# A change to a kernel

A Trainium2 kernel in Tile. Each change is traced through the code before it is run; then its result is given, and at the end why.

## The inputs

From the reference program:

~~~python
D_MODEL = 2048
BATCH = 1
SEQ = 256
DEPTH = 1
HEAD_DIM = 128
ATTN_GROUPS = ((128, 1), (512, 4), (2048, 16))
HEADS_PER_GROUP = 4
N_ATTN_HEADS = HEADS_PER_GROUP * len(ATTN_GROUPS)
ATTN_WIDTH = N_ATTN_HEADS * HEAD_DIM
ATTN_OUT_WIDTH = HEADS_PER_GROUP * HEAD_DIM
ROPE_THETA = 10000.0
POOL_WINDOWS = (2, 4, 8, 16)
POOL_GROUP_DIM = D_MODEL // 8
POOL_WIDTH = len(POOL_WINDOWS) * POOL_GROUP_DIM
N_MEM = 256
MEM_HEADS = 4
MEM_HEAD_DIM = D_MODEL // 8
MEM_WIDTH = MEM_HEADS * MEM_HEAD_DIM
N_BRANCHES = 3
IN_COLS = POOL_WIDTH + 3 * ATTN_WIDTH + MEM_WIDTH + N_BRANCHES * D_MODEL
D_FF = 5632
EPS = 1e-6
NEG = -1e30
kernel_name = "hybrid_gated_pool_dilated_mem_encoder"
_drawn_inputs = setup_inputs
def setup_inputs(seed: int = 0) -> dict:
    key = jax.random.key(seed)
    ks = iter(jax.random.split(key, 32))
    L = DEPTH
    def w(shape, fan_in):
        return jax.random.normal(next(ks), shape, jnp.float32) * fan_in ** -0.5
    def gain(shape):
        return 1.0 + 0.02 * jax.random.normal(next(ks), shape, jnp.float32)
    return {
        "x": jax.random.normal(next(ks), (BATCH, SEQ, D_MODEL), jnp.float32),
        "mem": jax.random.normal(next(ks), (BATCH, N_MEM, D_MODEL), jnp.float32),
        "positions": jnp.broadcast_to(jnp.arange(SEQ, dtype=jnp.int32), (BATCH, SEQ)),
        "ffn1_norm": gain((L, D_MODEL)),
        "ffn1_w_gate": w((L, D_MODEL, D_FF), D_MODEL),
        "ffn1_w_up": w((L, D_MODEL, D_FF), D_MODEL),
        "ffn1_w_down": w((L, D_FF, D_MODEL), D_FF),
        "mix_norm": gain((L, D_MODEL)),
        "w_in": w((L, D_MODEL, IN_COLS), D_MODEL),
        "b_gate": 0.01 * jax.random.normal(next(ks), (L, N_BRANCHES * D_MODEL), jnp.float32),
        "pool_w": w((L, len(POOL_WINDOWS), POOL_GROUP_DIM, POOL_GROUP_DIM), POOL_GROUP_DIM),
        "pool_scale": gain((L, POOL_WIDTH)),
        "mem_norm": gain((L, D_MODEL)),
        "w_mem_kv": w((L, D_MODEL, 2 * MEM_WIDTH), D_MODEL),
        "w_up_pool": w((L, POOL_WIDTH, D_MODEL), POOL_WIDTH),
        "w_up_attn": w((L, ATTN_OUT_WIDTH, D_MODEL), ATTN_OUT_WIDTH),
        "w_up_mem": w((L, MEM_WIDTH, D_MODEL), MEM_WIDTH),
        "w_out": w((L, D_MODEL, D_MODEL), D_MODEL),
        "ffn2_norm": gain((L, D_MODEL)),
        "ffn2_w_gate": w((L, D_MODEL, D_FF), D_MODEL),
        "ffn2_w_up": w((L, D_MODEL, D_FF), D_MODEL),
        "ffn2_w_down": w((L, D_FF, D_MODEL), D_FF),
        "final_norm": gain((D_MODEL,)),
    }
def setup_inputs(seed=0):
    import zlib
    import numpy as np
    out = dict(_drawn_inputs(seed))
    spreads = {}
    factors = {'ffn1_norm': 6.409,
     'mix_norm': 5.801,
     'b_gate': 35.837,
     'pool_scale': 20.088,
     'mem_norm': 35.058,
     'ffn2_norm': 25.261,
     'final_norm': 21.102}
    for name, (base, spread) in spreads.items():
        noise = np.random.default_rng([zlib.crc32(name.encode()), seed]).standard_normal(out[name].shape)
        drawn = base * np.exp(spread * noise) if base else spread * noise
        out[name] = __import__('jax').numpy.asarray(drawn.astype(out[name].dtype))
    for name, factor in factors.items():
        out[name] = (out[name] * factor).astype(out[name].dtype)
    return out
~~~

## The kernel

This version passes the check below. Parts that the changes do not touch are left out, as marked.

~~~python
from contextlib import ExitStack
import numpy as np
import concourse.bass as bass
import concourse.tile as tile
from concourse import mybir
from concourse._compat import with_exitstack
F32 = mybir.dt.float32
F32R = mybir.dt.float32r
BF16 = mybir.dt.bfloat16
I32 = mybir.dt.int32
AF = mybir.ActivationFunctionType
ALU = mybir.AluOpType
AX = mybir.AxisListType
P = 128
S = 256
T = S // P
D = 2048
KB = D // P
DFF = 5632
CW = 512
NCH = D // CW
EPS = 1e-6
NEG = -1e30
HEADS = 4
GROUPS = ((128, 1), (512, 4), (2048, 16))
WINDOWS = (2, 4, 8, 16)
POOLW = 1024
ATTNW = 1536
MEMW = 1024
C_Q = POOLW
C_K = C_Q + ATTNW
C_V = C_K + ATTNW
C_M = C_V + ATTNW
C_G = C_M + MEMW
# ... lines 35 to 42 stand in the diff
        314159265358979323846264338327950288419716939937510582097494459230781640628620899,
        10 ** 80,
    )
    rest = 1 / (2 * pi)
    parts = []
    for bits in (14, 26, 38, 50, 62):
        n = int(rest * 2 ** bits)
        parts.append(float(n) / 2.0 ** bits)
        rest -= Fraction(n, 2 ** bits)
    return parts
@with_exitstack
def tile_encoder_layer(ctx: ExitStack, tc: tile.TileContext, a: dict, out: bass.AP):
    nc = tc.nc
    sb = ctx.enter_context(tc.tile_pool(name="sb", bufs=1))
    ps = ctx.enter_context(tc.tile_pool(name="ps", bufs=1, space=bass.MemoryType.PSUM))
    count = [0]
    def nm(s):
# ... lines 60 to 66 stand in the diff
        return sb.tile(shape, dtype, tag="tmp", bufs=4, name=nm(name))
    def half_tmp(shape, dtype, name):
# ... lines 69 to 78 stand in the diff
            nc.vector.tensor_sub(lo, src, hi.bitcast(F32))
# ... lines 80 to 102 stand in the diff
        later.extend((f, soon) for f in work)
    def pop(ticks):
        due = max([k + 1 for k, (_, soon) in enumerate(later) if soon], default=0)
        n = max(-(-due // ticks), -(-len(later) // SPREAD))
        for _ in range(min(n, len(later))):
            later.pop(0)[0]()
# ... lines 109 to 120 stand in the diff
            order += [[(kb + k, t) for t in range(T)] for k in range(4)]
        if last:
            tail = sum(order[-6:], [])
            order = order[:-6] + [[x for x in tail if x[1] == t] for t in range(T)]
        W = {}
# ... lines 126 to 165 stand in the diff
        def piece(i):
            for j in range(4):
                nc.vector.transpose(to[32 * j : 32 * j + 32, :, :, i], frm[32 * i : 32 * i + 32, :, :, j])
        return [lambda i=i: piece(i) for i in range(4)]
    def transposed(src, gain=None):
        L = lslot()
        pending.add(id(L))
        y = tmp([P, 4, S], "turned")
        def split_piece(half):
            r = slice(2 * half, 2 * half + 2)
            if gain is None:
                split(L[:, 0, r], L[:, 1, r], y[:, r])
            else:
                for j in range(2 * half, 2 * half + 2):
                    split(L[:, 0, j], L[:, 1, j], y[:, j], gain[:, j : j + 1])
            if half:
                pending.discard(id(L))
        queue(*turn_pieces(y, src))
# ... lines 184 to 190 stand in the diff
    def rstd_of(ssq, nt=T, r=None):
        if r is None:
            r = rstd_tile(nt)
        v, q = small([P, nt]), small([P, nt])
        nc.vector.reduce_sum(v, ssq, axis=AX.X)
        nc.vector.tensor_scalar(v, v, 1.0 / D, EPS, op0=ALU.mult, op1=ALU.add)
        nc.scalar.activation(q, v, AF.Sqrt)
        nc.vector.reciprocal(r, q)
        nc.vector.tensor_mul(q, r, r)
        nc.vector.tensor_mul(q, q, v)
        nc.vector.tensor_scalar(q, q, -0.5, 1.5, op0=ALU.mult, op1=ALU.add)
        nc.vector.tensor_mul(r, r, q)
        return r
    def late_rstd(ssq):
        r = rstd_tile()
        queue(lambda: rstd_of(ssq, r=r))
# ... lines 207 to 271 stand in the diff
        freq = tmp([P, H], "freq")
        pos_i = sb.tile([P, T], I32, name="pos_i")
        pos = small([P, T], "pos")
        work = slot([P, 14, T * H], F32, "angle")
        hi_r = slot([P, T * H], F32R, "hi_r")
        whole = slot([P, 10, T * H], F32, "whole")
# ... lines 278 to 284 stand in the diff
            nc.vector.tensor_copy(pos, pos_i)
            for t in range(T):
                nc.vector.tensor_scalar(ang[:, t * H : (t + 1) * H], freq, pos[:, t : t + 1], None, op0=ALU.mult)
            nc.vector.tensor_copy(hi_r, ang)
            nc.vector.tensor_copy(hi, hi_r.bitcast(F32))
            nc.vector.tensor_sub(lo, ang, hi)
            for i, part in enumerate(turn_parts()):
                nc.vector.tensor_scalar(work[:, i], lo, part, None, op0=ALU.mult)
                nc.vector.tensor_scalar(work[:, 5 + i], hi, part, None, op0=ALU.mult)
        def within(m):
            nc.vector.tensor_scalar(whole, prod, m, -m, op0=ALU.add, op1=ALU.add)
            nc.vector.tensor_sub(prod, prod, whole)
        def wrap(x):
            nc.vector.tensor_scalar(whole[:, 0], x, ROUND, -ROUND, op0=ALU.add, op1=ALU.add)
            nc.vector.tensor_sub(x, x, whole[:, 0])
        def total():
            nc.vector.tensor_add(acc, work[:, 4], work[:, 9])
            wrap(acc)
            for i in (3, 8, 2, 7, 1, 6, 0, 5):
                nc.vector.tensor_add(acc, acc, work[:, i])
                wrap(acc)
        def tables():
            quarter = ang
            nc.vector.tensor_scalar_add(quarter, acc, 0.25)
            wrap(quarter)
            scale = float(np.float32(2 * np.pi))
            for t in range(T):
                c, s = quarter[:, t * H : (t + 1) * H], acc[:, t * H : (t + 1) * H]
                nc.scalar.activation(rope[:, t, 0, :H], c, AF.Sin, scale=scale)
                nc.scalar.activation(rope[:, t, 0, H:], c, AF.Sin, scale=scale)
                nc.scalar.activation(rope[:, t, 1, :H], s, AF.Sin, scale=-scale)
                nc.scalar.activation(rope[:, t, 1, H:], s, AF.Sin, scale=scale)
        return [load, angles, lambda: within(ROUND_FAR), lambda: within(ROUND), total, tables]
    mem_lhs_in = []
    mem_rstd = []
    def mem_pieces():
        ssq = ssq_tile()
        def squares(t):
            mt = slot([P, D], F32, "mem")
            nc.sync.dma_start(out=mt, in_=a["mem"][t * P : (t + 1) * P, :])
            for n in range(NCH):
                sumsq(ssq, t, n, mt[:, n * CW : (n + 1) * CW])
            if t == T - 1:
                mem_rstd.append(rstd_of(ssq))
        def operand(n):
            L = lslot()
            for f in chunk_lhs(L, a["memT"], n, g_mem):
# ... lines 332 to 347 stand in the diff
        src = X[:, :, n * CW : (n + 1) * CW]
# ... lines 349 to 355 stand in the diff
    )
    rstd2 = late_rstd(ssq2)
    def scaled_copy(dst, acc, r):
        def copy(t):
            nc.scalar.activation(dst[:, t], acc[t], AF.Copy, scale=r[:, t : t + 1])
        queue(*(lambda t=t: copy(t) for t in range(T)), soon=True)
    def scaled_split(dst, acc, r):
        def part(t):
            split(dst[:, 0, t], dst[:, 1, t], acc[t], r[:, t : t + 1])
        queue(*(lambda t=t: part(t) for t in range(T)), soon=True)
    w_in = a["w_in"]
    mem_lhs = [lslot() for _ in range(2)]
    THREE = ((1, 0), (0, 0), (0, 1))
    def mem_head(qT, kT, v, h):
        state = {}
        def scores():
            b = bank([P, T, S])
# ... lines 373 to 381 left out
            scale = 256 ** -0.5
            nc.vector.reduce_max(mx, b, axis=AX.X)
            nc.vector.tensor_scalar(mx, mx, -scale, None, op0=ALU.mult)
            p = half_tmp([P, T, S], F32, "pm")
            for t in range(T):
                nc.scalar.activation(
                    p[:, t], b[:, t], AF.Exp, bias=mx[:, t : t + 1], scale=scale, accum_out=den[:, t : t + 1]
                )
            nc.vector.reciprocal(den, den)
            for t in range(T):
                nc.vector.tensor_scalar(p[:, t], p[:, t], den[:, t : t + 1], None, op0=ALU.mult)
            state["p"] = p
        def turn(i):
            if i == 0:
                state["y"] = half_tmp([P, 2, S], F32, "pmT")
                state["turn"] = turn_pieces(state["y"], state["p"])
            state["turn"][i]()
        def values(L):
            y = state["y"]
            pT = tmp([P, 2, 2, S], "pTs", F32R)
            split(pT[:, 0], pT[:, 1], y)
            b = bank([P, 2, S])
# ... lines 404 to 412 left out
            split(L[:, 0, j : j + 2], L[:, 1, j : j + 2], b)
        return scores, turn, values
    for n in range(2):
        acc = gemm(mem_lhs_in, a["w_mem_kv"], 0, n * CW)
        s = tmp([P, T, CW], "km")
        scaled_copy(s, acc, mem_rstd[0])
        kT = transposed(s)
        acc = gemm(mem_lhs_in, a["w_mem_kv"], 0, MEMW + n * CW)
        v = slot([P, 2, T, CW], F32R, "vm")
        scaled_split(v, acc, mem_rstd[0])
        acc = gemm(lhs_mix, w_in, 0, C_M + n * CW)
        s = tmp([P, T, CW], "qm")
        scaled_copy(s, acc, rstd2)
        qT = transposed(s)
        pending.add(id(mem_lhs[n]))
        heads = [mem_head(qT, kT, v, h) for h in range(2)]
        turns = [[lambda i=i, turn=turn: turn(i) for i in range(4)] for _, turn, _ in heads]
        values = [lambda values=values, n=n: values(mem_lhs[n]) for _, _, values in heads]
        queue(heads[0][0])
        queue(*turns[0])
        queue(heads[1][0], values[0])
        queue(*turns[1])
        queue(values[1])
        queue(lambda n=n: pending.discard(id(mem_lhs[n])))
    band = slot([P, 4, T, S], F32R, "band")
    band_f = slot([P, 4, T, S], F32, "band_f")
    nc.sync.dma_start(out=band_f, in_=a["band"])
    def convert_band(g):
        nc.scalar.activation(band[:, g : g + 2], band_f[:, g : g + 2], AF.Copy)
    queue(*(lambda g=g: convert_band(g) for g in (0, 2)))
    pool_lhs = [lslot(), lslot()]
    def pooling(n, u):
        inv = tmp([P, 2, S], "inv")
        nc.sync.dma_start(out=inv, in_=a["inv_count"][:, 2 * n : 2 * n + 2, :])
        pw_f = tmp([P, 4, S], "pool_w")
# ... lines 448 to 450 left out
        pw = lslot()
        split(pw[:, 0], pw[:, 1], pw_f)
        pooled = lslot()
        for g in range(2):
            b = bank([P, 2, S])
            for cb in range(2):
                c = (2 * g + cb) * P
                for kb in range(T):
                    for part in (1, 0):
                        nc.tensor.matmul(
                            b[:, cb], u[:, part, kb, c : c + P], band[:, 2 * n + g, kb],
                            start=kb == 0 and part == 1, stop=kb == T - 1 and part == 0,
                        )
            m = tmp([P, 2, S], "mean")
            nc.vector.tensor_mul(m, b, inv[:, g].unsqueeze(1).to_broadcast([P, 2, S]))
            r = slice(2 * g, 2 * g + 2)
            split(pooled[:, 0, r], pooled[:, 1, r], m)
        L = pool_lhs[n]
        for g in range(2):
            b = bank([P, 2, S])
            for db in range(2):
                for cb in range(2):
                    j = 2 * g + cb
                    c = slice(db * P, (db + 1) * P)
# ... lines 475 to 479 left out
            for db in range(2):
                j = 2 * g + db
                s = pool_scale[:, 4 * n + j : 4 * n + j + 1]
                split(L[:, 0, j], L[:, 1, j], b[:, db], s)
    for n in range(2):
        pending.add(id(pool_lhs[n]))
        acc = gemm(lhs_mix, w_in, 0, n * CW)
        u = slot([P, 2, T, CW], F32R, "u")
        scaled_split(u, acc, rstd2)
        queue(lambda n=n, u=u: pooling(n, u))
        queue(lambda n=n: pending.discard(id(pool_lhs[n])))
    merged = [slot([P, T, 2 * CW], F32, "merged") for _ in range(2)]
# ... lines 492 to 498 stand in the diff
        acc = gemm(lhs_mix, w_in, 0, C_G + i * D + n * CW)
        g = tmp([P, T, CW], "gate")
        def gate(t, acc=acc):
            nc.vector.scalar_tensor_tensor(
                g[:, t], acc[t], rstd2[:, t : t + 1], bg, op0=ALU.mult, op1=ALU.add
            )
            nc.scalar.activation(g[:, t], g[:, t], AF.Sigmoid)
        queue(*(lambda t=t: gate(t) for t in range(T)), soon=True)
        if beside is not None:
            queue(beside)
        y = gemm(lhs, w_up, 0, n * CW)
        m = merged_chunk(n)
        def merge(t):
            if first:
                nc.vector.tensor_mul(m[:, t], y[t], g[:, t])
            else:
                nc.vector.tensor_mul(g[:, t], y[t], g[:, t])
                nc.vector.tensor_add(m[:, t], m[:, t], g[:, t])
        queue(*(lambda t=t: merge(t) for t in range(T)), soon=True)
    for n in range(NCH):
        gated(0, n, pool_lhs, a["w_up_pool"], True)
    def scale_rope():
        for t in range(T):
            nc.vector.tensor_scalar(rope[:, t], rope[:, t], rstd2[:, t : t + 1], None, op0=ALU.mult)
    queue(scale_rope)
    qkT = [slot([P, 2, HEADS, S], F32, "qkT") for _ in GROUPS]
    v01 = slot([P, 2, T, CW], F32, "v01")
    values = [v01[:, 0], v01[:, 1], slot([P, T, CW], F32, "v2")]
    for g in range(3):
        for sel, c0 in enumerate((C_Q, C_K)):
            acc = gemm(lhs_mix, w_in, 0, c0 + g * CW)
            r = tmp([P, T, CW], "rot")
            s = tmp([P, T, CW], "swap")
            def rotate(t, acc=acc, r=r, s=s):
                src = acc[t].rearrange("p (h d) -> p h d", h=HEADS)
                rt = r[:, t].rearrange("p (h d) -> p h d", h=HEADS)
                st = s[:, t].rearrange("p (h d) -> p h d", h=HEADS)
                cos, sin = rope[:, t, 0], rope[:, t, 1]
                nc.vector.tensor_mul(rt, src, cos.unsqueeze(1).to_broadcast([P, HEADS, P]))
                nc.vector.tensor_mul(
                    st[:, :, :H], src[:, :, H:], sin[:, :H].unsqueeze(1).to_broadcast([P, HEADS, H])
                )
                nc.vector.tensor_mul(
                    st[:, :, H:], src[:, :, :H], sin[:, H:].unsqueeze(1).to_broadcast([P, HEADS, H])
                )
                nc.vector.tensor_add(r[:, t], r[:, t], s[:, t])
            queue(*(lambda t=t, f=rotate: f(t) for t in range(T)), soon=True)
            queue(*turn_pieces(qkT[g][:, sel], r))
# ... lines 547 to 552 stand in the diff
            b = bank([P, 2 * S])
            blk = slice(t * P, (t + 1) * P)
            nc.tensor.matmul(b[:, :S], qkT[0][:, 0, h, blk], qkT[0][:, 1, h], start=True, stop=True)
            for g in (1, 2):
                c = S + (g - 1) * P
                nc.tensor.matmul(
                    b[:, c : c + P], qkT[g][:, 0, h, blk], qkT[g][:, 1, h, blk], start=True, stop=True
                )
            nc.vector.tensor_add(p[:, t], b, mask[:, t])
        mx, den = small([P, T]), small([P, T])
        scale = 128 ** -0.5
        nc.vector.reduce_max(mx, p, axis=AX.X)
        nc.vector.tensor_scalar(mx, mx, -scale, None, op0=ALU.mult)
        for t in range(T):
            nc.scalar.activation(
                p[:, t], p[:, t], AF.Exp, bias=mx[:, t : t + 1], scale=scale, accum_out=den[:, t : t + 1]
            )
        nc.vector.reciprocal(den, den)
        for t in range(T):
            nc.vector.tensor_scalar(p[:, t], p[:, t], den[:, t : t + 1], None, op0=ALU.mult)
        state["pT"] = tmp([P, 4, S], "pT")
        state["turn"] = turn_pieces(state["pT"], p)
    def mix_values(h, pT):
        b = bank([P, S])
        cols = slice(h * P, (h + 1) * P)
        for mb in range(T):
            nc.tensor.matmul(b, values[0][:, mb, cols], pT[:, mb], start=mb == 0, stop=False)
        for g in (1, 2):
            for t in range(T):
                blk = slice(t * P, (t + 1) * P)
                nc.tensor.matmul(
                    b[:, blk], values[g][:, t, cols], pT[:, 1 + g, blk], start=False, stop=g == 2 and t == T - 1
                )
        split(attn_lhs[0][:, 0, h], attn_lhs[0][:, 1, h], b)
    for n in range(NCH):
        state = {}
        queue(lambda h=n, state=state: scores(h, state))
        queue(*(lambda i=i, state=state: state["turn"][i]() for i in range(4)))
        gated(2, n, mem_lhs, a["w_up_mem"], False, lambda h=n, state=state: mix_values(h, state["pT"]))
    pending.add(id(attn_lhs[0]))
    queue(lambda: pending.discard(id(attn_lhs[0])))
    merged_lhs = []
# ... lines 595 to 601 stand in the diff
        xs = X[:, :, n * CW : (n + 1) * CW]
        def residual(t, n=n, acc=acc, xs=xs):
# ... lines 604 to 618 stand in the diff
            nc.scalar.activation(one, ssq4[:, 0, :1], AF.Sqrt)
        if n == NCH - 1:
            r = rstd_of(ssq4[:, t : t + 1], 1)
            rows = slice(t * P, (t + 1) * P)
            for c0, c1, c2 in ((0, 640, 1024), (1024, 1664, 2048)):
                nc.vector.tensor_scalar(XG[t][:, c0:c1], XG[t][:, c0:c1], r, None, op0=ALU.mult)
                nc.scalar.activation(XG[t][:, c1:c2], XG[t][:, c1:c2], AF.Copy, scale=r)
                (nc.scalar if c0 else nc.sync).dma_start(out=out[rows, c0:c2], in_=XG[t][:, c0:c2])
    ffn(lhs3, [rstd3], a["ffn2_w_gate"], a["ffn2_w_up"], a["ffn2_w_down"], after2)
    flush()
# ... lines 629 to 632 left out
def _token_order():
    r = np.arange(16).reshape(4, 4).T.reshape(-1)
    return (r[:, None] + 16 * np.arange(S // 16)).reshape(-1)
def _constants():
    i = _token_order()
    blocks = i.reshape(T, P)
    near = np.abs(blocks[:, :, None] - i) <= GROUPS[0][0] // 2
    apart = blocks[:, :, None] - blocks[:, None, :]
    keep = np.concatenate([near] + [apart % dil == 0 for _, dil in GROUPS[1:]], axis=2)
    mask = np.where(keep, 0.0, NEG).astype(np.float32).transpose(1, 0, 2)
    bands, counts = [], []
    for w in WINDOWS:
        lo, hi = np.clip(i - w // 2, 0, S), np.clip(i + w // 2 + 1, 0, S)
        inside = (i[:, None] >= lo) & (i[:, None] < hi)
        bands.append(inside - (hi - lo) * np.eye(S))
        counts.append(hi - lo)
    band = np.stack(bands).astype(np.float32).reshape(4, T, P, S).transpose(2, 0, 1, 3)
    inv = np.float32(1) / np.stack(counts).astype(np.float32)
    freq = np.float32(10000.0) ** (-np.arange(64, dtype=np.float32) / np.float32(64))
    return {
        "mask": mask,
        "band": band,
        "inv_count": np.broadcast_to(inv, (P, 4, S)),
        "freq": np.broadcast_to(freq.astype(np.float32), (P, 64)),
    }
def kernel(**inputs):
    import concourse.bacc as _bacc
    from concourse.bass_utils import run_bass_kernel_spmd as _run
    i = {k: np.asarray(v) for k, v in inputs.items()}
    order = _token_order()
    x = i["x"][0][order]
    def columns(v):
        return v.reshape(-1, P).T
    def blocks(v):
        return v.reshape(S, KB, P).transpose(2, 1, 0)
    def tiles(w):
        k, n = w.shape
        w = w.reshape(k // CW, 4, P, n // CW, CW).transpose(3, 0, 2, 1, 4)
        return w.reshape(n // CW, k // CW, P, 4 * CW)
    arrays = {
        "x": x,
        "xT": blocks(x),
        "mem": i["mem"][0],
        "memT": blocks(i["mem"][0]),
        "positions": i["positions"][0][order].reshape(T, P).T,
# ... lines 678 to 680 left out
        "final_norm": i["final_norm"].reshape(1, D),
    }
    for k in _MATRICES:
        arrays[k] = tiles(i[k][0])
# ... lines 685 to 687 left out
    arrays = {f"in_{k}": np.ascontiguousarray(v) for k, v in arrays.items()}
    nc = _bacc.Bacc("TRN2", target_bir_lowering=False, num_devices=1)
    args = {
        k[3:]: nc.dram_tensor(k, v.shape, mybir.dt.from_np(v.dtype), kind="ExternalInput").ap()
# ... lines 692 to 700 left out
~~~

## The check

Each version is built for the chip and then run in the instruction-level simulator with its race detector on. The run must end, and the outputs must be finite and agree with the reference within bounds. A version can fail by a data race, a semaphore race, a deadlock, NaN or inf, wrong values, a read of memory that it has not written, or a refusal by the build. The simulator fills memory that was never written with NaN and refuses most reads of bytes that still belong to an earlier tile. Tile gives a tile its slot at its first write; tiles of one tag take their slots in the order in which the code first writes them, while other ready work may be reordered; a deadlock over slots is found when the kernel is built.

## Change 1, to the kernel above

~~~diff
--- before.py
+++ after.py
@@ -35,8 +35,11 @@
 ROUND = 1.5 * 2.0 ** 23
 ROUND_FAR = 1.5 * 2.0 ** 33
 WARM = 9
-SPREAD = 16
-QUARTERS = {1: (0,), 2: (1,), 3: (2, 3)}
+SPREAD = 32
+SEVEN = (0, 2, 5)
+OPENING = (1, 0, 3, 2, 4, 5, 6, 7)
+QUARTERS = {3: (0,), 2: (1,), 4: (2,), 5: (3,)}
+PARTS = ((0, 2), (2, 5), (5, 8), (8, 11))
 def turn_parts():
     from fractions import Fraction
     pi = Fraction(
@@ -60,7 +63,7 @@
         count[0] += 1
         return f"{s}{count[0]}"
     def slot(shape, dtype=F32, name="slot"):
-        return sb.tile(shape, dtype, tag="slot", bufs=13, name=nm(name))
+        return sb.tile(shape, dtype, tag="slot", bufs=14, name=nm(name))
     def lslot():
         return slot([P, 2, 4, S], F32R, "lhs")
     def tmp(shape, name="tmp", dtype=F32):
@@ -69,10 +72,15 @@
         return sb.tile(shape, dtype, tag="half", bufs=2, name=nm(name))
     def small(shape, name="sm"):
         return sb.tile(shape, F32, tag="small", bufs=10, name=nm(name))
-    def acc_tile():
-        return ps.tile([P, T, CW], F32, tag="acc", bufs=2, name=nm("acc"))
-    def bank(shape):
-        return ps.tile(shape, F32, tag="bank", bufs=4, name=nm("bank"))
+    def psum(i, shape, name="bank"):
+        return ps.tile(shape, F32, tag=f"p{i}", bufs=1, name=nm(name))
+    turn = {"acc": 0, "bank": 0}
+    def acc_banks(sets=((0, 1), (2, 3))):
+        turn["acc"] += 1
+        return [psum(i, [P, CW], "acc") for i in sets[turn["acc"] % len(sets)]]
+    def bank(shape, among=(4, 5, 6, 7)):
+        turn["bank"] += 1
+        return psum(among[turn["bank"] % len(among)], shape)
     def split(hi, lo, src, scale=None):
         if scale is None:
             nc.scalar.activation(hi, src, AF.Copy)
@@ -80,23 +88,44 @@
         else:
             nc.scalar.activation(hi, src, AF.Copy, scale=scale)
             nc.vector.scalar_tensor_tensor(lo, src, scale, hi.bitcast(F32), op0=ALU.mult, op1=ALU.subtract)
-    def weights(w, row, col, piece=4, beside=()):
+    def operands():
+        return [sb.tile([P, 4, CW], F32R, tag=tag, bufs=2, name=nm(tag)) for tag in ("wh", "wl")]
+    def weights(w, row, col):
         wf = sb.tile([P, 4, CW], F32, tag="wf", bufs=3, name=nm("wf"))
-        block = w[col // CW, row // CW].rearrange("p (k c) -> p k c", k=4)
+        nc.sync.dma_start(out=wf, in_=w[col // CW, row // CW].rearrange("p (k c) -> p k c", k=4))
+        wh, wl = operands()
+        for r in (slice(0, 2), slice(2, 4)):
+            split(wh[:, r], wl[:, r], wf[:, r])
+        return wh, wl
+    def pair_weights(w, cols, j, seven, piece=2, beside=()):
+        wf = sb.tile([P, 4, CW], F32, tag="wf", bufs=3, name=nm("wf"))
         beside = list(beside)
-        halves = [
-            [sb.tile([P, 2, CW], F32R, tag=tag, bufs=4, name=nm(tag)) for tag in ("wh", "wl")] for _ in range(2)
-        ]
-        for k in range(0, 4, piece):
-            if beside:
-                beside.pop(0)()
-            nc.sync.dma_start(out=wf[:, k : k + piece], in_=block[:, k : k + piece])
-            step = min(piece, 2)
-            for j in range(k, k + piece, step):
-                wh, wl = halves[j // 2]
-                r = slice(j % 2, j % 2 + step)
-                split(wh[:, r], wl[:, r], wf[:, j : j + step])
-        return halves
+        wh, wl = operands()
+        raw = 3 if seven else 4
+        for n in range(2):
+            block = w[n][cols[n] // CW, j // 2].rearrange("p (k c) -> p k c", k=4)
+            for k in range(0, 2, piece):
+                if beside:
+                    beside.pop(0)()
+                r = slice(2 * n + k, 2 * n + k + piece)
+                nc.sync.dma_start(out=wf[:, r], in_=block[:, 2 * (j % 2) + k : 2 * (j % 2) + k + piece])
+                if piece < 2:
+                    split(wh[:, r], wl[:, r], wf[:, r])
+        if not seven:
+            if piece == 2:
+                for r in (slice(0, 2), slice(2, 4)):
+                    split(wh[:, r], wl[:, r], wf[:, r])
+            return wh, wl
+        sums = slot([P, 4, CW], F32, "sums")
+        nc.vector.tensor_add(sums[:, 0:2], wf[:, 1:3], wf[:, 3:4].to_broadcast([P, 2, CW]))
+        nc.vector.tensor_add(sums[:, 2], sums[:, 0], wf[:, 2])
+        nc.vector.tensor_add(sums[:, 3], sums[:, 2], wf[:, 0])
+        th, tl = slot([P, 4, CW], F32R, "sumsh"), slot([P, 4, CW], F32R, "sumsl")
+        for r in (slice(0, 2), slice(2, 4)):
+            nc.scalar.activation(th[:, r], sums[:, r], AF.Copy)
+        nc.vector.tensor_sub(tl, sums, th.bitcast(F32))
+        split(wh[:, :3], wl[:, :3], wf[:, :3])
+        return wh, wl, th, tl
     later = []
     pending = set()
     def queue(*work, soon=False):
@@ -109,12 +138,8 @@
     def flush():
         while later:
             later.pop(0)[0]()
-    def gemm(lhs, w, row, col, before=None, piece=None, last=False):
-        if last:
-            parts = [bank([P, CW]) for _ in range(T)]
-        else:
-            acc = acc_tile()
-            parts = [acc[:, t] for t in range(T)]
+    def gemm(lhs, w, row, col, last=False, sets=((0, 1), (2, 3))):
+        parts = acc_banks(sets)
         n = 4 * len(lhs)
         order = []
         for kb in range(0, n, 4):
@@ -126,40 +151,176 @@
         for pairs in order:
             for kb, t in pairs:
                 if kb // 4 not in W:
-                    beside = before(kb // 4) if before is not None else ()
-                    W[kb // 4] = weights(w, row + kb * P, col, piece(kb // 4) if piece else 4, beside or ())
+                    W[kb // 4] = weights(w, row + kb * P, col)
                 L = lhs[kb // 4]
                 if t == 0 and kb % 4 == 0 and id(L) in pending:
                     flush()
-                if t == 0 and kb % 2 == 0 and kb:
-                    pop((n - kb) // 2)
-                wh, wl = W[kb // 4][kb // 2 % 2]
-                hi = L[:, 0, kb % 4, t * P : (t + 1) * P]
-                lo = L[:, 1, kb % 4, t * P : (t + 1) * P]
-                nc.tensor.matmul(parts[t], lo, wh[:, kb % 2], start=kb == 0, stop=False)
-                nc.tensor.matmul(parts[t], hi, wh[:, kb % 2], start=False, stop=False)
-                nc.tensor.matmul(parts[t], hi, wl[:, kb % 2], start=False, stop=kb == n - 1)
+                if t == 0 and kb:
+                    pop(n - kb)
+                wh, wl = W[kb // 4]
+                k = kb % 4
+                hi = L[:, 0, k, t * P : (t + 1) * P]
+                lo = L[:, 1, k, t * P : (t + 1) * P]
+                nc.tensor.matmul(parts[t], lo, wh[:, k], start=kb == 0, stop=False)
+                nc.tensor.matmul(parts[t], hi, wh[:, k], start=False, stop=False)
+                nc.tensor.matmul(parts[t], hi, wl[:, k], start=False, stop=kb == n - 1)
         return parts
+    SEVEN_PRODUCTS = {
+        "q1": (2, 0, 1), "q6": (6, 1, 2), "q7": (5, 1, 1), "q5": (4, 1, 0), "q2": (0, 0, 0), "q4": (1, 1, 3), "q3": (7, 0, 2),
+    }
+    EIGHT_PRODUCTS = {"q2": (0, 0), "q4": (1, 0), "q3": (0, 1), "q8": (1, 1)}
+    BANK = {"q1": 0, "q6": 1, "q7": 2, "q5": 3, "q2": 4, "q4": 5, "q3": 6, "q8": 7}
+    def pair_gemm(lhs, w, cols, order, out, after_seven=(), before=None, pieces=None):
+        Q = {}
+        def product(q, lhsh, lhsl, wh, wl, first, final):
+            if q not in Q:
+                Q[q] = psum(BANK[q], [P, CW], q)
+            nc.tensor.matmul(Q[q], lhsl, wh, start=first, stop=False)
+            nc.tensor.matmul(Q[q], lhsh, wh, start=False, stop=False)
+            nc.tensor.matmul(Q[q], lhsh, wl, start=False, stop=final)
+        def steps(j, W, uses, total):
+            kind, L = lhs[j]
+            if kind:
+                for q, (i, sums, b) in SEVEN_PRODUCTS.items():
+                    uses[q] += 1
+                    yield q, (L[:, 0, i], L[:, 1, i], W[2 * sums][:, b], W[2 * sums + 1][:, b]), uses[q] == 1, uses[q] == total[q]
+            else:
+                tile, half = L
+                for q, (t, n) in EIGHT_PRODUCTS.items():
+                    for k in range(2):
+                        uses[q] += 1
+                        tok = slice(t * P, (t + 1) * P)
+                        b = 2 * n + k
+                        yield q, (
+                            tile[:, 0, 2 * half + k, tok], tile[:, 1, 2 * half + k, tok], W[0][:, b], W[1][:, b]
+                        ), uses[q] == 1, uses[q] == total[q]
+        sevens = [j for j in order if lhs[j][0]]
+        total = {q: 0 for q in BANK}
+        for j in order:
+            if lhs[j][0]:
+                for q in SEVEN_PRODUCTS:
+                    total[q] += 1
+            else:
+                for q in EIGHT_PRODUCTS:
+                    total[q] += 2
+        uses = {q: 0 for q in BANK}
+        left = sum(7 if lhs[j][0] else 8 for j in order)
+        for j in order:
+            if id(lhs[j]) in pending:
+                flush()
+            beside = before(j) if before is not None else ()
+            W = pair_weights(w, cols, j, lhs[j][0], pieces(j) if pieces else 2, beside or ())
+            for i, (q, ops, first, final) in enumerate(steps(j, W, uses, total)):
+                product(q, *ops, first, final)
+                left -= 1
+                if final:
+                    finish(q, Q, out)
+                if left:
+                    pop(left)
+            if j == sevens[-1]:
+                queue(*after_seven, soon=True)
+    def finish(q, Q, out):
+        (c11, c21), (c12, c22) = [[out[n][:, t] for t in range(T)] for n in range(2)]
+        if q == "q1":
+            nc.scalar.activation(c11, Q["q1"], AF.Copy)
+        elif q == "q6":
+            Q["v"] = half_tmp([P, CW], F32, "v")
+            nc.vector.tensor_sub(Q["v"], Q["q6"], c11)
+        elif q == "q7":
+            nc.vector.tensor_sub(c21, Q["q7"], Q["v"])
+        elif q == "q5":
+            nc.vector.tensor_add(c12, Q["q5"], Q["v"])
+            nc.vector.tensor_sub(c22, Q["q5"], c21)
+        else:
+            c = {"q2": c11, "q4": c21, "q3": c12, "q8": c22}[q]
+            nc.vector.tensor_add(c, Q[q], c)
     one = sb.tile([P, 1], F32, name="one")
     nc.vector.memset(one, 1.0)
     nc.scalar.activation(one, one, AF.Copy)
     idle_in = slot([P, CW], BF16, "idle")
     nc.vector.memset(idle_in, 0.0)
-    idle_out = bank([P, CW])
+    idle_out = psum(7, [P, CW], "idle")
     for _ in range(WARM):
         nc.tensor.matmul(idle_out, idle_in[:, :P], idle_in, start=True, stop=True)
     gains = sb.tile([P, 4 * KB + 8], F32, name="gains")
     nc.sync.dma_start(out=gains, in_=a["gains"])
     g_ffn1, g_mix, g_mem, g_ffn2 = (gains[:, i * KB : (i + 1) * KB] for i in range(4))
     pool_scale = gains[:, 4 * KB :]
+    ident = sb.tile([P, P], F32, name="ident")
+    nc.gpsimd.memset(ident, 1.0)
+    nc.gpsimd.affine_select(
+        out=ident, in_=ident, pattern=[[-1, P]], base=0, channel_multiplier=1, compare_op=ALU.is_equal, fill=0.0
+    )
     X = sb.tile([P, T, D], F32, name="X")
-    def chunk_lhs(L, src, n, gain, piece=4):
+    def chunk_lhs(L, src, n, gain):
         xt = tmp([P, 4, S], "xt")
-        def part(j):
-            nc.sync.dma_start(out=xt[:, j : j + piece], in_=src[:, 4 * n + j : 4 * n + j + piece, :])
-            for k in range(j, j + piece):
+        def part():
+            nc.sync.dma_start(out=xt, in_=src[:, 4 * n : 4 * n + 4, :])
+            for k in range(4):
                 split(L[:, 0, k], L[:, 1, k], xt[:, k], gain[:, 4 * n + k : 4 * n + k + 1])
-        return [lambda j=j: part(j) for j in range(0, 4, piece)]
+        return [part]
+    def pair_tiles():
+        kept, tiles = [], []
+        for j in range(KB // 2):
+            if j in SEVEN:
+                tiles.append((True, slot([P, 2, 8, P], F32R, "seven")))
+            else:
+                if len(kept) % 2 == 0:
+                    shared = lslot()
+                kept.append(j)
+                tiles.append((False, (shared, (len(kept) - 1) % 2)))
+        return tiles
+    def fill_pair(place, src, gain):
+        seven, L = place
+        if not seven:
+            tile, half = L
+            def part(k):
+                j = 2 * half + k
+                split(tile[:, 0, j], tile[:, 1, j], src()[:, k], gain[:, k : k + 1])
+            return [lambda k=k: part(k) for k in range(2)]
+        F = tmp([P, 8, P], "blocks")
+        def own(k):
+            nc.scalar.activation(
+                F[:, 2 * k : 2 * k + 2], src()[:, k].rearrange("p (t c) -> p t c", t=T), AF.Copy, scale=gain[:, k : k + 1]
+            )
+        def sums():
+            nc.vector.tensor_sub(F[:, 4], F[:, 3], F[:, 1])
+            nc.vector.tensor_sub(F[:, 5], F[:, 2], F[:, 3])
+            nc.vector.tensor_sub(F[:, 6], F[:, 2], F[:, 4])
+            nc.vector.tensor_sub(F[:, 7], F[:, 0], F[:, 6])
+        def parts():
+            split(L[:, 0], L[:, 1], F)
+        return [lambda: own(0), lambda: own(1), sums, parts]
+    def turn_steps(src, half, among, then):
+        state = {}
+        def one(k, t):
+            if not state:
+                state["b"] = bank([P, 2, S], among)
+            c = (2 * half + k) * P
+            nc.tensor.transpose(state["b"][:, k, t * P : (t + 1) * P], src[:, t, c : c + P], ident)
+        return [lambda k=k, t=t: one(k, t) for k in range(2) for t in range(T)] + then(lambda: state["b"])
+    def turned_lhs(src, among, gain=None):
+        L = lslot()
+        pending.add(id(L))
+        def then(half):
+            def part(b, k=slice(0, 2)):
+                r = slice(2 * half + k.start, 2 * half + k.stop)
+                split(L[:, 0, r], L[:, 1, r], b()[:, k], None if gain is None else gain[:, r])
+                if half and k.stop == 2:
+                    pending.discard(id(L))
+            if gain is None:
+                return lambda b: [lambda: part(b)]
+            return lambda b: [lambda k=k: part(b, slice(k, k + 1)) for k in range(2)]
+        return L, [f for half in range(2) for f in turn_steps(src, half, among, then(half))]
+    def turned_pairs(places, n, src, among, gain):
+        pieces = []
+        for half in range(2):
+            place = places[2 * n + half]
+            pending.add(id(place))
+            g = gain[:, 2 * half : 2 * half + 2]
+            pieces += turn_steps(src, half, among, lambda b, place=place, g=g: fill_pair(place, b, g))
+            pieces.append(lambda place=place: pending.discard(id(place)))
+        return pieces
     def turn_pieces(dst, src):
         to = dst.rearrange("p k (t i c) -> p t k i c", t=T, c=32)
         frm = src.rearrange("p t (k j c) -> p t k j c", j=4, c=32)
@@ -184,7 +345,7 @@
         queue(*(lambda half=half: split_piece(half) for half in range(2)))
         return L
     def sumsq(ssq, t, n, src):
-        junk = sb.tile([P, CW], BF16, tag="junk", bufs=1, name=nm("junk"))
+        junk = half_tmp([P, CW], BF16, "junk")
         nc.scalar.activation(junk, src, AF.Square, accum_out=ssq[:, t, n : n + 1])
     def rstd_tile(nt=T):
         return sb.tile([P, nt], F32, tag="rstd", bufs=4, name=nm("rstd"))
@@ -207,65 +368,64 @@
         return r
     def ssq_tile():
         return sb.tile([P, T, NCH], F32, tag="ssq", bufs=2, name=nm("ssq"))
-    lhs1 = [lslot() for _ in range(NCH)]
+    lhs1 = pair_tiles()
     ssq1 = ssq_tile()
     rstd1 = []
-    def load_x(n):
-        return chunk_lhs(lhs1[n], a["xT"], n, g_ffn1, 1 if n == 0 else 2)
-    def load_rows(k, then):
-        quarters = QUARTERS.get(k, ())
-        for q in quarters:
+    def load_x(j):
+        xt = half_tmp([P, 2, S], F32, "xt")
+        step = 1 if j == OPENING[0] else 2
+        fill = fill_pair(lhs1[j], lambda: xt, g_ffn1[:, 2 * j : 2 * j + 2])
+        def part(k):
+            nc.sync.dma_start(out=xt[:, k : k + step], in_=a["xT"][:, 2 * j + k : 2 * j + k + step, :])
+            for f in fill[k : k + step] if step == 1 else fill:
+                f()
+        def rows(q):
             t, half = q // 2, slice((q % 2) * D // 2, (q % 2 + 1) * D // 2)
             nc.sync.dma_start(out=X[:, t, half], in_=a["x"][t * P : (t + 1) * P, half])
-            def squares(q=q, t=t):
+            def squares():
                 for n in (2 * (q % 2), 2 * (q % 2) + 1):
                     sumsq(ssq1, t, n, X[:, t, n * CW : (n + 1) * CW])
             queue(squares)
-        if QUARTERS[3][-1] in quarters:
-            queue(lambda: rstd1.append(rstd_of(ssq1)))
-            queue(*then, soon=True)
+        pieces = [lambda k=k: part(k) for k in range(0, 2, step)]
+        return pieces + [lambda q=q: rows(q) for q in QUARTERS.get(j, ())]
     def ffn(lhs, rstd, w_gate, w_up, w_down, after_chunk, operand=None, first=None, side=()):
-        side = list(side)
-        done = 0
-        for part, chunks in enumerate(((0, 6), (6, 11))):
+        for part, chunks in enumerate(PARTS):
             hT = []
+            turns = []
             for c in range(*chunks):
                 opening = c == 0 and first is not None
-                kw = dict(before=first, piece=lambda k: 1 if k == 0 else 2) if opening else {}
-                gate = gemm(lhs, w_gate, 0, c * CW, **kw)
-                s = tmp([P, T, CW], "silu")
-                def silu(t, s=s, gate=gate):
-                    nc.scalar.activation(s[:, t], gate[t], AF.Silu, scale=rstd[0][:, t : t + 1])
-                after = [lambda t=t, f=silu: f(t) for t in range(T)]
-                if not opening:
-                    queue(*after, soon=True)
-                if side:
-                    queue(side.pop(0))
-                up = gemm(lhs, w_up, 0, c * CW, before=(lambda k: load_rows(k, after)) if opening else None)
-                def product(t, s=s, up=up):
+                kw = dict(before=first, pieces=lambda j: 1 if j == OPENING[0] else 2) if opening else {}
+                g, u = tmp([P, T, CW], "gate"), tmp([P, T, CW], "up")
+                order = OPENING if opening else range(KB // 2)
+                pair_gemm(lhs, (w_gate, w_up), (c * CW, c * CW), order, (g, u), turns, **kw)
+                if opening:
+                    queue(lambda: rstd.append(rstd_of(ssq1)), soon=True)
+                def silu(t, g=g):
+                    nc.scalar.activation(g[:, t], g[:, t], AF.Silu, scale=rstd[0][:, t : t + 1])
+                def product(t, g=g, u=u):
                     nc.vector.scalar_tensor_tensor(
-                        s[:, t], up[t], rstd[0][:, t : t + 1], s[:, t], op0=ALU.mult, op1=ALU.mult
+                        u[:, t], u[:, t], rstd[0][:, t : t + 1], g[:, t], op0=ALU.mult, op1=ALU.mult
                     )
-                queue(*(lambda t=t, f=product: f(t) for t in range(T)), soon=True)
-                hT.append(transposed(s))
-                if side:
-                    queue(side.pop(0))
+                queue(*(lambda t=t, f=f: f(t) for t in range(T) for f in (silu, product)), soon=True)
+                L, turns = turned_lhs(u, (0, 1) if c + 1 < chunks[1] else (4, 5))
+                hT.append(L)
+            queue(*turns)
+            pieces = list(side[part]) if side else []
             for n in range(NCH):
-                last = part == 1 and n == NCH - 1 and first is None
-                acc = gemm(hT, w_down, done * CW, n * CW, last=last)
-                def residual(t, n=n, acc=acc, part=part):
+                final = part == len(PARTS) - 1
+                acc = gemm(
+                    hT, w_down, chunks[0] * CW, n * CW, last=final and n == NCH - 1 and first is None, sets=((0, 1), (2, 3))
+                )
+                def residual(t, n=n, acc=acc, final=final):
                     xs = X[:, t, n * CW : (n + 1) * CW]
                     nc.vector.scalar_tensor_tensor(xs, acc[t], 0.5, xs, op0=ALU.mult, op1=ALU.add)
-                    if part == 1:
+                    if final:
                         after_chunk(n, t)
                 queue(*(lambda t=t, f=residual: f(t) for t in range(T)), soon=True)
-                if part == 1 and operand is not None:
+                if final and operand is not None:
                     operand(n)
-                if side:
-                    queue(side.pop(0))
-            done = chunks[1]
-        assert not side
-    mask = sb.tile([P, T, 2 * S], F32, name="mask")
+                for _ in range(-(-len(pieces) // (NCH - n))):
+                    queue(pieces.pop(0))
     rope = sb.tile([P, T, 2, P], F32, name="rope")
     H = 64
     def rope_pieces():
@@ -278,7 +438,6 @@
         ang, hi, lo, acc = work[:, 10], work[:, 11], work[:, 12], work[:, 13]
         prod = work[:, :10]
         def load():
-            nc.sync.dma_start(out=mask, in_=a["mask"])
             nc.sync.dma_start(out=freq, in_=a["freq"])
             nc.sync.dma_start(out=pos_i, in_=a["positions"])
         def angles():
@@ -332,16 +491,9 @@
                 f()
             mem_lhs_in.append(L)
         return [lambda t=t: squares(t) for t in range(T)], [lambda n=n: operand(n) for n in range(NCH)]
-    def idle():
-        pass
     def side_work():
         mem_ssq, mem_ops = mem_pieces()
-        pieces = rope_pieces()
-        pieces = [idle] + pieces + [idle] + mem_ssq
-        pieces += [idle] * (12 + NCH - len(pieces)) + [idle, idle]
-        for f in mem_ops:
-            pieces += [f, idle]
-        return pieces
+        return [rope_pieces(), mem_ssq, [], mem_ops]
     lhs_mix = []
     ssq2 = ssq_tile()
     def after1(n, t):
@@ -349,7 +501,9 @@
         sumsq(ssq2, t, n, src[:, t])
     def operand1(n):
         src = X[:, :, n * CW : (n + 1) * CW]
-        lhs_mix.append(transposed(src, g_mix[:, 4 * n : 4 * n + 4]))
+        L, pieces = turned_lhs(src, (4, 5, 6, 7), g_mix[:, 4 * n : 4 * n + 4])
+        lhs_mix.append(L)
+        queue(*pieces)
     ffn(
         lhs1, rstd1, a["ffn1_w_gate"], a["ffn1_w_up"], a["ffn1_w_down"], after1,
         operand1, first=load_x, side=side_work(),
@@ -492,7 +646,7 @@
     def merged_chunk(n):
         return merged[n // 2][:, :, (n % 2) * CW : (n % 2 + 1) * CW]
     def gated(i, n, lhs, w_up, first, beside=None):
-        bg = sb.tile([P, CW], F32, tag="bg", bufs=2, name=nm("bg"))
+        bg = half_tmp([P, CW], F32, "bg")
         nc.sync.dma_start(
             out=bg, in_=a["b_gate"][:, i * D + n * CW : i * D + (n + 1) * CW].partition_broadcast(P)
         )
@@ -547,6 +701,8 @@
         acc = gemm(lhs_mix, w_in, 0, C_V + g * CW)
         scaled_copy(values[g], acc, rstd2)
     attn_lhs = [lslot()]
+    mask = slot([P, T, 2 * S], F32, "mask")
+    nc.sync.dma_start(out=mask, in_=a["mask"])
     def scores(h, state):
         p = tmp([P, T, 2 * S], "p")
         for t in range(T):
@@ -595,7 +751,7 @@
     for n in range(NCH):
         gated(1, n, attn_lhs, a["w_up_attn"], False)
         merged_lhs.append(transposed(merged_chunk(n)))
-    lhs3 = []
+    lhs3 = pair_tiles()
     ssq3 = ssq_tile()
     for n in range(NCH):
         acc = gemm(merged_lhs, a["w_out"], 0, n * CW)
@@ -604,15 +760,18 @@
             nc.vector.tensor_add(xs[:, t], acc[t], xs[:, t])
             sumsq(ssq3, t, n, xs[:, t])
         queue(*(lambda t=t, f=residual: f(t) for t in range(T)), soon=True)
-        lhs3.append(transposed(xs, g_ffn2[:, 4 * n : 4 * n + 4]))
+        queue(*turned_pairs(lhs3, n, xs, (4, 5, 6, 7), g_ffn2[:, 4 * n : 4 * n + 4]))
     rstd3 = late_rstd(ssq3)
     ssq4 = ssq_tile()
-    gf = slot([P, D], F32, "gf")
-    XG = [slot([P, D], F32, "xg") for _ in range(T)]
+    gains4 = []
+    XG = []
     def after2(n, t):
         c = slice(n * CW, (n + 1) * CW)
         if n == 0 and t == 0:
-            nc.sync.dma_start(out=gf, in_=a["final_norm"].partition_broadcast(P))
+            gains4.append(slot([P, D], F32, "gf"))
+            XG.extend(slot([P, D], F32, "xg") for _ in range(T))
+            nc.sync.dma_start(out=gains4[0], in_=a["final_norm"].partition_broadcast(P))
+        gf = gains4[0]
         sumsq(ssq4, t, n, X[:, t, c])
         nc.vector.tensor_mul(XG[t][:, c], X[:, t, c], gf[:, c])
         if n == 2 and t == T - 1:
~~~

### Trace

1. Diff in order, no judgement.
   - Constants: `SPREAD` 16→32; `SEVEN`, `OPENING`, `QUARTERS` and `PARTS` set chunking.
   - Tag `slot` 13→14 buffers.
   - PSUM: tags `acc` (2 buffers of 2 banks) and `bank` (4) become eight tags `p0`..`p7`, one buffer each. `bank` rotates over 4..7, `acc_banks` over (0,1),(2,3).
   - `weights` is rewritten; `pair_weights` adds three slots, `sums`, `sumsh`, `sumsl`.
   - `pair_gemm` and `finish`: seven-product scheme, banks 0..7.
   - `ident`; `turn_steps`, `turned_lhs`, `turned_pairs`: PE transposes.
   - `junk`, `bg`, `xt`, `v` join tag `half`.
   - `load_x`, `ffn` and `side_work` are reorganised; memory operands move to the last part's down projections.
   - `mask` becomes a `slot` tile; `lhs3` becomes pair tiles; `gf`, `XG` are made late.

2. Seven-product algebra. F0..F3 = A11, A21, A12, A22; F4 = A22−A21, F5 = A12−A22, F6 = A12−F4, F7 = A11−F6. wf0..3 = B11, B21, B12, B22; sums = B21+B22, B12+B22, B21+B22+B12, all four. With v = q6−q1, `finish` gives c22 = q5−q7+v = A21B12+A22B22, c12 = q5+v+q3 = A11B12+A12B22, c21 = q7−v+q4 = A21B11+A22B21, c11 = q1+q2. All four are right.

3. Does an eight-product finish before its base value is written? The last seven is j=5 in both orders; j=6 and 7 are eights, so q2, q4, q3 and q8 end at j=7, after q1, q6, q7 and q5 have finished. `uses[q] == total[q]` closes it.

4. Opening loads. j=1 has two parts and four `beside` visits; j=3, 2, 4, 5 have one part and one row piece against two visits. Every piece runs. `rstd.append` is queued behind the squares, and `silu` behind it. Closed.

5. Operands. `turn_steps` writes F32 transposes to PSUM, which ScalarE and VectorE read. Each new VectorE instruction has one PSUM tensor, as in `tensor_sub(Q["v"], Q["q6"], c11)`. The Trainium skill on PSUM allows one PSUM input per VectorE instruction. The GpSimd work on `ident` is in SBUF. No illegal operand is seen.

6. SBUF bytes: slot 14×8192=114688, tmp 16384, half 4096, wf 24576, wh and wl 32768, X 16384, rope 2048, gains 288, ident 512, small pieces about 576: 212320. Against the passing version the change is +8192−1024 (junk)−4096 (mask)−4096 (bg)+512 = −512. Space fits; PSUM is exactly eight banks.

7. Tag `half`, two buffers: can `bg` block a memory head's `p` and `y`? Each later `scaled_split(..., soon=True)` forces the work ahead of it out during the following gemm, so all heads are emitted before `gated(0, 0)`. No hold there.

8. Memory operands. Side list 3 queues one `operand(n)` per down projection. Does `mem_lhs_in` hold four tiles when `gemm(mem_lhs_in, ...)` evaluates `n = 4 * len(lhs)`? In part (8,11) `hT` has three tiles, so a gemm makes 11 pops. Gemm 0 meets the pending last `hT` and flushes. Each iteration then queues 2 residuals + 12 turn pieces + 1 operand = 15.
   - Gemm 1: `due`=2, length 15, one pop a tick, 4 left.
   - Gemm 2: length 19, `due`=6, 8 left.
   - Gemm 3: length 23, `due`=10, 12 left.
   - 33 items have run; operands stand at places 15, 30, 45, 60.

9. So only two operands are appended. `late_rstd` only queues; no flush stands before the first memory gemm. That gemm contracts 8 of 16 row blocks. Its 7 pops at two each reach the third operand, so the second contracts 12. Keys and values of the first memory chunk would be finite and wrong. This is certain if the kernel builds.

10. Slots in attention, since `mask` joined the tag. Live when `mix_values(0)` first writes `attn_lhs[0]`: `lhs_mix` 4, `mem_lhs` 2, `merged` 2, `qkT` 3, `v01` 1, `v2` 1, `mask` 1 = 14, with `attn_lhs` the 15th. The old version had 14 for 13 buffers, the same deficit, so it is resolved here: the old split waited while later work went ahead; banks of one four-buffer tag let `scores(1)` to `scores(3)` run with mix results holding up to three, and `qkT` came free after head 3.

11. Does that escape survive the fixed rotation? FIFO order is scores(0), turns, mix(0), scores(1), turns, mix(1), scores(2). `scores` calls `bank` twice and `mix_values` once, with no other caller between. Let the first be place i of the four tags:
    - scores(0): i, i+1.
    - mix(0): i+2, held until `split(attn_lhs[0][:, 0, h], ...)`.
    - scores(1): i+3, i.
    - mix(1): i+1, held likewise.
    - scores(2): i+2.
    With `bufs=1` on each tag, the first matmul of scores(2) needs mix(0)'s bank, whose reader needs a slot for `attn_lhs`.

12. Can any slot come free before scores(2)? `qkT` and `mask` are read through scores(3); `v01` and `v2` through mix(3); `lhs_mix` through `gated(1, 3)`; `merged` at least through `gated(1, 1)`. Only `mem_lhs` remains, released by the up gemm of `gated(2, 3)`.

13. Can that gemm run past the blockage? Tag `tmp` is first written in code order: p of head 2, written by `tensor_add(p[:, t], b, mask[:, t])`, then pT, then the gate tile of `gated(2, 2)`. The p tile waits for the blocked bank, so this gate cannot be written and its accumulator banks stay unread. The gate gemm of `gated(2, 3)` takes that same set, as two sets alternate, and waits. Its silent gate tile is also later in `tmp`. The up gemm's merged result cannot free a set either, since `merge` needs the gate tile. So `mem_lhs` is not released, and the cycle closes: `attn_lhs` slot → scores(3) → scores(2) → mix(0)'s bank → `attn_lhs` slot.

14. Remaining places. FFN1 pairs hold 6 `lhs1` + up to 3 `hT` + 3 sums tiles = 12, within 14. FFN2 is alike, and `gf` with `XG` come when `lhs3` has been read. During `w_out`, 4 `merged_lhs` + 6 `lhs3` fit. Transposes of a pair go to banks 0 and 1 after q1 and q6 finish. No further cycle is found.

15. Weighing. Two faults stand: the slot and bank cycle, found while building, and the truncated memory contraction, visible only in a run. The build comes first, so a deadlock is forecast. Should the scheduler escape it, wrong values would follow.

Verdict before the run: it deadlocks (chance of passing: 4 in 100).

### Result

The version deadlocked.

~~~text
DeadlockException: Deadlock detected!
Tile lhs1178_8974 (needed by I-9188, InstActivation from kernel.py::86) is waiting for a slot of tag 'slot' of pool 'sb' (bufs=14); all of that tag's slots are held by lhs700_4925, lhs716_5043, lhs733_5171, lhs751_5300, lhs753_5302, lhs754_5303, mask1179_8975, merged927_6743, merged928_6744, qkT1035_7635, qkT1036_7636, qkT1037_7637, v011038_7638, v21039_7639.
Tile bg1304_9987 (needed by I-9988, InstDMACopy from kernel.py::650) is waiting for a slot of tag 'half' of pool 'sb' (bufs=2); all of that tag's slots are held by bg1242_9481, bg1273_9734.
Tile bank1249_9516 (needed by I-9517, InstMatmult from kernel.py::711) is waiting for a slot of tag 'p5' of pool 'ps' (bufs=1); all of that tag's slots are held by bank1207_9181.
Tile acc1274_9736 (needed by I-9746, InstMatmult from kernel.py::164) is waiting for a slot of tag 'p0' of pool 'ps' (bufs=1); all of that tag's slots are held by acc1243_9483.
Tile acc1275_9737 (needed by I-9749, InstMatmult from kernel.py::164) is waiting for a slot of tag 'p1' of pool 'ps' (bufs=1); all of that tag's slots are held by acc1244_9484.
Tile bank1280_9769 (needed by I-9770, InstMatmult from kernel.py::711) is waiting for a slot of tag 'p4' of pool 'ps' (bufs=1); all of that tag's slots are held by bank1238_9434.
Tile wh1289_9845 (needed by I-9847, InstActivation from kernel.py::86) is waiting for a slot of tag 'wh' of pool 'sb' (bufs=2); all of that tag's slots are held by wh1277_9740, wh1286_9797.
Tile wf1301_9955 (needed by I-9956, InstDMACopy from kernel.py::95) is waiting for a slot of tag 'wf' of pool 'sb' (bufs=3); all of that tag's slots are held by wf1288_9843, wf1291_9875, wf1297_9910.
If the tiles on a line above must be live at the same time, raise bufs= for their tag or give some of them another tag.
  line 854, in kernel: with tile.TileContext(nc) as tc:
~~~

## Trying a fix

Steps 10 to 13: `lhs1178` finds all 14 `slot` buffers held, `mask1179` and `v21039` included; `bank1249` waits on `bank1207`. Each fills half its slot, so one shared tile cures it where the total in step 6 leaves little space. Step 9's short contraction needs a flush too.

~~~diff
--- before.py
+++ after.py
@@ -519,4 +519,5 @@
         queue(*(lambda t=t: part(t) for t in range(T)), soon=True)
     w_in = a["w_in"]
+    flush()
     mem_lhs = [lslot() for _ in range(2)]
     THREE = ((1, 0), (0, 0), (0, 1))
@@ -678,5 +679,6 @@
     qkT = [slot([P, 2, HEADS, S], F32, "qkT") for _ in GROUPS]
     v01 = slot([P, 2, T, CW], F32, "v01")
-    values = [v01[:, 0], v01[:, 1], slot([P, T, CW], F32, "v2")]
+    v2m = slot([P, 2, T, CW], F32, "v2m")
+    values = [v01[:, 0], v01[:, 1], v2m[:, 0]]
     for g in range(3):
         for sel, c0 in enumerate((C_Q, C_K)):
@@ -702,5 +704,5 @@
         scaled_copy(values[g], acc, rstd2)
     attn_lhs = [lslot()]
-    mask = slot([P, T, 2 * S], F32, "mask")
+    mask = v2m[:, 1]
     nc.sync.dma_start(out=mask, in_=a["mask"])
     def scores(h, state):
@@ -763,4 +765,5 @@
         queue(*turned_pairs(lhs3, n, xs, (4, 5, 6, 7), g_ffn2[:, 4 * n : 4 * n + 4]))
     rstd3 = late_rstd(ssq3)
+    flush()
     ssq4 = ssq_tile()
     gains4 = []
~~~

Attention now needs 14 slots, exactly the buffers, in unchanged bytes. The first flush completes `mem_lhs_in`. The second cures a hidden cycle that step 14 missed: 26 items remain before FFN2, so pair 7's transposes would seek `p4` to `p7` after `q2`, `q4`, `q3`, `q8` hold them until j=7, which needs pair 7. The remaining risk is a race or another fault in code the build never reached. Chance of passing: 80 in 100.

The patched version passed the check.

The run shows that the three edits together let the build finish and pass the check; by the recount above, sharing one tile between `mask` and `v2` alone would leave the FFN2 cycle. The patched version was not run on a chip. The patch cures the slot cycle. Neither `flush()` was tested alone, so the short contraction and the FFN2 cycle rest on recounting. The flushes give up spreading queued work through the gemms that follow. For memory, listing each tile at once and marking it in `pending` should also do by the code; that was not run.

## Why change 1 failed

Tiles live together under one tag may not outnumber its `bufs`, unless the work that frees a slot can run without the waiting write; `bufs=14` and the `bufs=1` PSUM tags state both limits in the code. Before the change, `mask` had its own tile, and one four-buffer `bank` tag let later scores run past held mix results.

On a chip. The build stops while the instructions are being ordered, so no program exists and nothing reaches a chip.

The trace in hindsight. Steps 10 to 13 decided the result, and the message shows the slot, bank and accumulator waits that they name. Step 5's "Each new VectorE instruction has one PSUM tensor" holds only as "at most one", since instructions such as `nc.vector.tensor_add(sums[:, 2], sums[:, 0], wf[:, 2])` read SBUF alone.

Step 14's "No further cycle is found" does not stand up to a recount of the queue at the start of FFN2: its slot totals leave out that `lhs3` is filled through banks which the pair products then hold. The build stopped in attention, so no run shows that cycle. The step's "Transposes of a pair go to banks 0 and 1" holds only for the chunks of a part before its last: `turned_lhs` gets `(4, 5)` for the last one, and `turned_pairs` is called with `(4, 5, 6, 7)`.

Steps 8 and 9 name a second fault, and the recount agrees with them. The patched version calls `flush()` before the first memory gemm, which puts all four operands in the list. The failing run says nothing on that fault, and the passing run does not isolate it.

To carry over. When a pooled PSUM tag is split into fixed single-buffer tags or a long-lived tile joins a full SBUF tag, count the tiles live at the next first write, then follow the rotation to see whether work that would free a slot must wait for a bank held by that very write.
